# A change to a kernel

A Trainium2 kernel in Tile. Each change is traced through the code before it is run; then its result is given, and at the end why.

## The inputs

From the reference program:

~~~python
D_MODEL = 1024
BATCH = 1
SEQ = 256
DEPTH = 2
D_CONV_A = 512
CONV_A_WIDTH = 3
D_CONV_B = 512
CONV_B_WIDTH = 31
N_HEADS = 16
HEAD_DIM = 64
D_ATTN = N_HEADS * HEAD_DIM
BLOCK_Q = 128
N_GROUPS = 4
EXPERTS_PER_GROUP = 8
N_EXPERTS = N_GROUPS * EXPERTS_PER_GROUP
TOP_K = 2
D_EXPERT = 512
ROW_CHUNK = 256
LN_EPS = 1e-5
DEEPNORM_ALPHA = (2 * DEPTH) ** 0.25
DEEPNORM_BETA = (8 * DEPTH) ** -0.25
N_EVEN = (DEPTH + 1) // 2
N_ODD = DEPTH // 2
D_IN_EVEN = 3 * D_CONV_A + 2 * D_CONV_B
D_MIX_EVEN = D_CONV_A + D_CONV_B
RMS_EPS = 1e-6
ROPE_THETA = 500000.0
SSD_HEAD_DIM = 64
SSD_D_INNER = D_MODEL
SSD_HEADS = SSD_D_INNER // SSD_HEAD_DIM
SSD_GROUPS = 4
SSD_D_STATE = 128
SSD_CONV = 4
SSD_CHUNK = 256
SSD_CONV_DIM = SSD_D_INNER + 2 * SSD_GROUPS * SSD_D_STATE
DIL_PAIRS = ((128, 1), (512, 4), (2048, 16))
DIL_HEAD_DIM = 64
DIL_HEADS_PER_GROUP = 8
DIL_HEADS = DIL_HEADS_PER_GROUP * len(DIL_PAIRS)
DIL_QKV = DIL_HEADS * DIL_HEAD_DIM
MOBA_HEAD_DIM = 64
def setup_inputs(seed=0):
    out = dict(first_inputs(seed))
    for name, value in second_inputs(seed + 1).items():
        if name != "x":
            out[name + "_2"] = value
    return out
def setup_inputs(seed=0):
    import zlib
    import numpy as np
    out = dict(_drawn_inputs(seed))
    spreads = {}
    factors = {'even_conv_b_bias': 3.97,
     'even_norm_b_b': 7.411,
     'router_group_b': 8.0,
     'router_expert_b': 6.291,
     'even_conv_b_2': 6.188,
     'even_q_norm_2': 8.0,
     'even_k_norm_2': 8.0,
     'odd_norm_w_2': 5.751,
     'odd_q_norm_2': 8.0,
     'odd_k_norm_2': 8.0}
    for name, (base, spread) in spreads.items():
        noise = np.random.default_rng([zlib.crc32(name.encode()), seed]).standard_normal(out[name].shape)
        drawn = base * np.exp(spread * noise) if base else spread * noise
        out[name] = jnp.asarray(drawn.astype(out[name].dtype))
    for name, factor in factors.items():
        out[name] = (out[name] * factor).astype(out[name].dtype)
    return out
~~~

## The kernel

This version passes the check below. Parts that the changes do not touch are left out, as marked.

~~~python
from contextlib import ExitStack
import numpy as np
import concourse.bass as bass
import concourse.tile as tile
from concourse import mybir
from concourse.bass import ds
from concourse.masks import make_identity
F32 = mybir.dt.float32
F32R = mybir.dt.float32r
BF = mybir.dt.bfloat16
I32 = mybir.dt.int32
AF = mybir.ActivationFunctionType
OP = mybir.AluOpType
AX = mybir.AxisListType
ENG = mybir.EngineType
T = 256
D = 1024
KD = D // 128
DX = 512
NE = 32
CAP = 32
ALPHA = float(np.float32(4 ** 0.25))
LN_EPS = 1e-5
RMS_EPS = 1e-6
NEG = -1e30
SLAB = 2048
def _offsets(parts):
    table, o = {}, 0
    for nm, w in parts:
        table[nm] = (o, w)
        o += w
    return table, o
SMALL_A = _offsets([("conv_b", 124), ("conv_a", 12), ("conv_bias", 4), ("nb_g", 4), ("nb_b", 4)])
SMALL_B = _offsets([("wr", 2 * 8 * 40), ("br", 80), ("lncol", 4 * 16), ("norm_e", 8), ("norm_o", 8), ("ssd_norm", 8), ("cb2", 16),
                    ("cw2", 64), ("qkcol", 4), ("qk16", 64), ("dt_bias", 16), ("a_log", 16), ("d_skip", 8), ("wdt", 128), ("hm", 2),
                    ("cos", 16), ("sin", 16)])
RING_A, RING_B = 4, 8
RING_C, RING_D = (4, 4), (2, 2)
NDIAG = 8
PRIO = 1000
WARM = 8
def _dense_order():
    order = []
    def blocks(name, cols, rows=KD):
        for c in cols:
            for k0 in range(0, rows, 4):
                order.append((name, k0 * 128, c if isinstance(c, list) else [(c, 512)]))
    def pairs(name, rows=KD):
        for k0 in range(0, rows, 4):
            for c in (0, 512):
                order.append((name, k0 * 128, [(c, 512)]))
    blocks("even_w_in", [[(1536, 256), (2048, 256)], [(1792, 256), (2304, 256)], 512, 1024, 0])
    pairs("even_w_out")
    blocks("odd_w_qkv", range(0, 3072, 512))
    pairs("odd_w_o")
    blocks("even_w_in_2", [2048, 3088, 2560, 3600, 1024, 4112, 1536, 4624, 5136, 5648, 0] + [6160 + 512 * i for i in range(4)] + [512])
    pairs("even_w_out_2", 12)
    blocks("odd_w_in_2", [0, 1024, 512, 1536, 2048, 3072, 2560, 3584])
    pairs("odd_w_out_2")
    return order
DENSE = _dense_order()
def kernel_body(tc, A, out, stop=None):
    nc = tc.nc
    st = ExitStack()
    with st:
        _body(tc, nc, A, out, stop, st)
def _body(tc, nc, A, out, stop, st):
    PE, DVE, ACT, POOL, SP = nc.tensor, nc.vector, nc.scalar, nc.gpsimd, nc.sync
    const = st.enter_context(tc.tile_pool(name="const", bufs=1))
    mm_p = st.enter_context(tc.tile_pool(name="mm", bufs=4, space=bass.MemoryType.PSUM))
    tp_p = st.enter_context(tc.tile_pool(name="tp", bufs=2, space=bass.MemoryType.PSUM))
    def pool(name, bufs=1, side=None):
        return tc.tile_pool(name=name, bufs=bufs, reuse_waits="tile", **({"side": side} if side else {}))
    def mm(name="mm"):
        return [mm_p.tile([128, 512], F32, name=name, tag="mm") for _ in range(2)]
    def tp(name="tp", tag="tp"):
        if tag == "tp":
            tag = "tp%d" % (state["tp"] % 2)
            state["tp"] += 1
        return tp_p.tile([128, 512], F32, name=name, tag=tag)
    seq = []
    state = {"tp": 0, "issued": 0, "used": 0}
    tiles = {}
    rings = {}
    def open_ring(name, n, upto, side=None):
        ctx = ExitStack()
        rings[name] = (ctx.enter_context(pool("ring" + name, n, side)), n, upto, ctx, "slab")
    def close_ring(name):
        rings.pop(name)[3].close()
    def dense_slabs(n):
        for _ in range(n):
            i = sum(ap.tensor.name == A["dense"].tensor.name for ap in seq)
            seq.append(A["dense"][i].rearrange("p (k f) -> p k f", k=4))
    def moe_slabs(l):
        for g in range(NE // 4):
            for w, nk in ((A["expert_w_up"], KD), (A["expert_w_down"], DX // 128)):
                for k in range(nk):
                    for e in (4 * g, 4 * g + 2):
                        seq.append(w[l, e:e + 2, k * 128:(k + 1) * 128, :].rearrange("e p f -> p e f"))
    def issue_ahead(upto=None):
        while state["issued"] < (len(seq) if upto is None else upto):
            i = state["issued"]
            free = [r for r, (_, n, end, _, _) in rings.items()
                    if i < end and sum(1 for t in tiles.values() if t[1] == r) < n]
            if not free:
                break
            t = rings[free[0]][0].tile([128, SLAB], F32, name="slab", tag=rings[free[0]][4])
            ap = seq[i]
            v = t.rearrange("p (a f) -> p a f", a=ap.shape[1])
            for a in ((slice(0, 2), slice(2, 4)) if i == 0 else (slice(None),)):
                SP.dma_start(v[:, a], ap[:, a])
                if i == 0:
                    yield
            tiles[i] = (t, free[0])
            state["issued"] += 1
    def issue(upto=None):
        for _ in issue_ahead(upto):
            pass
    def next_slab():
        issue()
        i = state["used"]
        state["used"] += 1
        return tiles.pop(i)[0]
# ... lines 124 to 130 left out
    xn = const.tile([128, 2, D], F32, name="xn")
    smallA = const.tile([128, SMALL_A[1]], F32, name="smallA")
    smallB = const.tile([128, SMALL_B[1]], F32, name="smallB")
    keep = st.enter_context(tc.tile_pool(name="keep", bufs=1))
    def pair(nm, shape=(KD, T)):
        return (keep.tile([128] + list(shape), F32R, name=nm + "h", tag="xh"),
                keep.tile([128] + list(shape), F32R, name=nm + "l", tag="xl"))
    st.callback(lambda: [close_ring(r) for r in list(rings)[::-1]])
    open_ring("A", RING_A, 1 << 30)
    open_ring("B", RING_B, moe_ends[1])
    def sm(nm, i=None, n=1):
        t, table = (smallA, SMALL_A[0]) if nm in SMALL_A[0] else (smallB, SMALL_B[0])
        o, w = table[nm]
        return t[:, o:o + w] if i is None else t[:, o + i:o + i + n]
    ident = const.tile([128, 128], F32, name="ident")
    make_identity(nc, ident)
    ones = const.tile([128, 128], F32, name="ones")
    DVE.memset(ones, 1.0)
    diff = const.tile([128, 128], F32, name="diff")
    POOL.iota(diff, pattern=[[1, 128]], base=0, channel_multiplier=-1, allow_small_or_imprecise_dtypes=True)
    iota = const.tile([128, 128], F32, name="iota")
    POOL.iota(iota, pattern=[[1, 128]], base=0, channel_multiplier=0, allow_small_or_imprecise_dtypes=True)
    onesb = const.tile([128, 128], BF, name="onesb")
    DVE.memset(onesb, 1.0)
    before = const.tile([128, 128], BF, name="before")
    DVE.tensor_scalar(before, diff, 0.0, None, op0=OP.is_gt)
    beforef = const.tile([128, 32], F32, name="beforef")
    DVE.tensor_scalar(beforef, diff[:, 0:32], 0.0, None, op0=OP.is_gt)
    upto = const.tile([128, 128], F32, name="upto")
    DVE.tensor_scalar(upto, diff, 0.0, None, op0=OP.is_ge)
    mhalf = const.tile([128, 16], F32, name="mhalf")
    POOL.memset(mhalf, -0.5)
    epsc = const.tile([128, 2], F32, name="epsc")
    DVE.memset(epsc[:, 0:1], LN_EPS)
    DVE.memset(epsc[:, 1:2], RMS_EPS)
    def split(ap, hi, lo, scale=None):
        if scale is None:
            ACT.copy(hi, ap)
            DVE.tensor_sub(lo, ap, hi.bitcast(F32))
        else:
            ACT.activation(hi, ap, AF.Copy, scale=scale)
            DVE.scalar_tensor_tensor(lo, ap, scale, hi.bitcast(F32), op0=OP.mult, op1=OP.subtract)
    lo_eng = [DVE]
    def order(inst, after):
        tc.add_manual_dep(inst.ins, after.ins.name,
                          mybir.DependencyInfo(mybir.DependencyClass.NoSync, mybir.DependencyReason.DATA),
                          reason="table set")
    def silu(dst, x):
        ACT.activation(dst, x, AF.Tanh, scale=0.5)
        DVE.scalar_tensor_tensor(dst, dst, 1.0, x, op0=OP.add, op1=OP.mult)
    unit = [1, 5]
    def split_unit(pool, s, k):
        n, bufs = unit
        wh = pool.tile([128, n, 512], F32R, name="wh", tag="wh", bufs=bufs)
        wl = pool.tile([128, n, 512], F32R, name="wl", tag="wl", bufs=bufs)
        src = s[:, k * 512:(k + n) * 512].rearrange("p (k f) -> p k f", k=n)
        with tc.high_priority(offset=PRIO):
            i = ACT.copy(wh, src)
            eng = lo_eng.pop(0) if len(lo_eng) > 1 else lo_eng[0]
            j = eng.tensor_tensor(wl, src, wh.bitcast(F32), op=OP.subtract)
        return wh, wl, i, j
    def split_slab(pool):
        pre = state.pop("pre", None)
        s = None if pre else next_slab()
        for u in range(0, 4, unit[0]):
            wh, wl, _, _ = pre[u // unit[0]] if pre else split_unit(pool, s, u)
            yield u, wh, wl
    def block_T(pool, xh, xl, nk=KD):
        ps = [m.rearrange("p (c t) -> p c t", c=2) for m in mm()]
        for k0 in range(0, nk, 4):
            for k1, wh, wl in split_slab(pool):
                for c in range(4):
                    for k in range(unit[0]):
                        cs = slice(c * 128, (c + 1) * 128)
                        kk = k0 + k1 + k
                        first, last = kk == 0 and c % 2 == 0, kk == nk - 1 and c % 2 == 1
                        o = ps[c // 2][:, c % 2]
                        PE.matmul(o, wh[:, k, cs], xh[:, kk], start=first, stop=False, skip_group_check=True)
# ... lines 209 to 211 left out
    def half_N(pool, xh, xl, ps, k0, first, last, behind={}):
        for k1, wh, wl in split_slab(pool):
            for tt in range(2):
                ts = slice(tt * 128, (tt + 1) * 128)
                for k in range(unit[0]):
                    kk = k1 + k
                    i = PE.matmul(ps[tt], xh[:, k0 + kk, ts], wh[:, k], start=first and kk == 0, stop=False)
                    if k1 in behind and k == 0:
                        order(i, behind[k1])
                    PE.matmul(ps[tt], xh[:, k0 + kk, ts], wl[:, k], start=False, stop=False)
                    PE.matmul(ps[tt], xl[:, k0 + kk, ts], wh[:, k], start=False, stop=last and kk == 3)
    def head_N(pool, xh, xl):
        ps = mm()
        w = [h for _ in range(2) for h in split_slab(pool)]
        for tt in range(2):
            ts = slice(tt * 128, (tt + 1) * 128)
            for i, (_, wh, wl) in enumerate(w):
                for k in range(unit[0]):
                    kk = unit[0] * i + k
                    PE.matmul(ps[tt], xh[:, kk, ts], wh[:, k], start=kk == 0, stop=False)
                    PE.matmul(ps[tt], xh[:, kk, ts], wl[:, k], start=False, stop=False)
                    PE.matmul(ps[tt], xl[:, kk, ts], wh[:, k], start=False, stop=kk == KD - 1)
        return ps
    def block_N(pool, xh, xl, nk=KD):
        ps = mm()
        for k0 in range(0, nk, 4):
            half_N(pool, xh, xl, ps, k0, k0 == 0, k0 + 4 == nk)
        return ps
    rt = keep
    def ln_gb(pool, l, which, rows):
        ACT.dma_start(rows[0:8], A["lnrows"])
        gb = pool.tile([128, 2, D], F32, name="gb", tag="gb", bufs=1)
        for i in range(2):
            for h in range(2):
                p = tp()
                r = 2 * (2 * which + i) + l
                PE.matmul(p, ident[0:8, r:r + 1].to_broadcast([8, 128]), rows[0:8, h * 512:(h + 1) * 512],
                          start=True, stop=True)
                ACT.copy(gb[:, i, h * 512:(h + 1) * 512], p)
        return gb
    def ln_rows(pool, l, which, after):
        gb = pool.tile([128, 2, D], F32, name="gb", tag="gb", bufs=1)
        for i in range(2):
            r = 2 * (2 * which + i) + l
            order(ACT.dma_start(gb[:, i], A["lnrows"][r:r + 1].to_broadcast([128, D])), after)
        return gb
    def ln_col(l, which, k):
        return (sm("lncol", (2 * which) * 16 + l * 8 + k), sm("lncol", (2 * which + 1) * 16 + l * 8 + k))
    def ln_stats(tt, s):
        mv = rt.tile([128, 4], F32, name="mv%d" % tt)
        DVE.bn_aggr(mv[:, 0:2], s)
        DVE.tensor_scalar(mv[:, 2:3], mv[:, 1:2], LN_EPS, None, op0=OP.add)
        POOL.tensor_tensor(mv[:, 2:3], mv[:, 2:3], mhalf[:, 0:1], op=OP.pow)
        DVE.scalar_tensor_tensor(mv[:, 3:4], mv[:, 0:1], -1.0, mv[:, 2:3], op0=OP.mult, op1=OP.mult)
        return mv
    def ln_hat(tt, z, s, dst):
        mv = ln_stats(tt, s)
        DVE.tensor_scalar(dst[:, 512:1024], z[1], mv[:, 0:1], mv[:, 2:3], op0=OP.subtract, op1=OP.mult)
        ACT.activation(dst[:, 0:512], z[0], AF.Identity, scale=mv[:, 2:3], bias=mv[:, 3:4])
    def tail_N(pool, xh, xl, k0, m2, each):
        s = [next_slab() for _ in range(2)]
        n, bufs = unit
        todo = [(k, b) for k in range(0, 4, n) for b in range(2)]
        late = min(len(todo), bufs - bufs % 2)
        after = None
        def products(tt, k, b, w, after):
            ts = slice(tt * 128, (tt + 1) * 128)
            for j in range(n):
                kk = k0 + k + j
                mine = PE.matmul(m2[tt][b], xh[:, kk, ts], w[0][:, j], start=False, stop=False)
                if after:
                    order(mine, after)
                PE.matmul(m2[tt][b], xh[:, kk, ts], w[1][:, j], start=False, stop=False)
                after = PE.matmul(m2[tt][b], xl[:, kk, ts], w[0][:, j], start=False, stop=k + j == 3)
            return after
# ... lines 287 to 291 left out
        for tt in range(2):
            for k, b in sorted(w, key=lambda u: u[::-1]) if tt else w:
                last = products(tt, k, b, w[k, b], after)
                after = None
            after = last
            each(tt)
    def bc(ap, shape):
        return ap.to_broadcast(shape)
    def small(nm, *shape, dt=F32):
        return rt.tile([128] + list(shape), dt, name=nm)
# ... lines 302 to 315 left out
    def mix_end(l, pool, xh, xl, m2, zT, wg, wb):
        lg = small("lg", 2, 40)
        R = {nm: small("r_" + nm, *sh, dt=dt) for nm, sh, dt in (
            ("gm", (2, 8), F32), ("gi", (2, 8), mybir.dt.uint32), ("g1", (2, 4), F32), ("pr", (2, 4, 8), F32),
            ("el", (2, 8), F32), ("em", (2, 8), F32), ("ei", (2, 8), mybir.dt.uint32), ("e12", (2, 2, 8), F32),
            ("t8", (2, 8), F32), ("ab", (2, NE), BF), ("rk", (2, NE), F32))}
        R["lg"] = lg
        def each(tt):
            z = [xn[:, tt, 0:512], xn[:, tt, 512:1024]]
            s = small("bns%d" % tt, 2, 6)
            x = zT[tt]
# ... lines 327 to 360 left out
        xhat = keep.tile([128, 2, D], F32, name="xhat", tag="xh")
        for h in range(2):
            for tt, mv in enumerate(mvs):
                hs = slice(h * 512, (h + 1) * 512)
                ACT.activation(xhat[:, tt, hs], xn[:, tt, hs], AF.Identity, scale=mv[:, 2:3], bias=mv[:, 3:4])
        return R, xhat
    def ranks(R):
        rk, ab = R["rk"], R["ab"]
        q = tp()
        PE.matmul(q[:, 0:32], before, ab[:, 0], start=True, stop=True)
        PE.matmul(q[:, 32:64], onesb, ab[:, 0], start=True, stop=False)
        PE.matmul(q[:, 32:64], before, ab[:, 1], start=False, stop=True)
        DVE.tensor_add(rk, rk, q[:, 0:64].rearrange("p (a e) -> p a e", a=2))
        return rk
# ... lines 375 to 398 left out
    def chunks(ab):
# ... lines 400 to 408 left out
        PE.matmul(q[:, 32:64], bc(nch[0:32, 0:1], [32, 128]), beforef[0:32, 0:32], start=True, stop=True)
        ends = small("ends", 2, NE)
        DVE.tensor_copy(ends, q[:, 0:64].rearrange("p (a e) -> p a e", a=2))
        tot = small("tot", 2, dt=I32)
        DVE.tensor_copy(tot[:, 0:1], ends[:, 0, 31:32])
        ctr = small("ctr", 4)
        DVE.memset(ctr[:, 0:1], 0.0)
        return ends, tot, ctr
    def moe(l, R, xhat, gb0, right):
        with ExitStack() as ms:
# ... lines 419 to 422 left out
            def one_more(nm, where, tag):
                issue()
                rings[nm] = (where, 1, moe_ends[l], None, tag)
                issue()
                rings.pop(nm)
            one_more("F", keep, "xl")
            one_more("E", pe, "gb")
            def by_expert(ap, slots):
                return ap.rearrange("p (e s) -> p e s", s=CAP) if len(slots.shape) == 3 else ap
            def gather(slots, rank, xg):
                pm = pg.tile([128, 2, 128], F32, name="pm", tag="pm")
                for tt in range(2):
                    last = DVE.tensor_tensor(by_expert(pm[:, tt], slots), rank[tt], slots, op=OP.is_equal)
                for k0 in range(0, KD, 4):
                    q = tp()
                    for k in range(k0, k0 + 4):
                        for tt in range(2):
                            PE.matmul(q[:, (k - k0) * 128:(k - k0 + 1) * 128], xhat[:, tt, k * 128:(k + 1) * 128], pm[:, tt],
                                      start=k == k0 and tt == 0, stop=k == k0 + 3 and tt == 1, skip_group_check=True)
                    for k in range(k0, k0 + 4):
                        g, b = ln_col(l, 0, k)
                        src = q[:, (k - k0) * 128:(k - k0 + 1) * 128]
                        if k % 2 == 0:
                            ACT.activation(xg[:, k], src, AF.Identity, scale=g, bias=b)
                        else:
                            DVE.tensor_scalar(xg[:, k], src, g, b, op0=OP.mult, op1=OP.add)
                return pm, last
            def turn_back(pm, slots, wgt, back):
                pwm = pg.tile([128, 2, 128], F32, name="pwm", tag="pwm")
                for tt in range(2):
                    DVE.tensor_tensor(by_expert(pwm[:, tt], slots), by_expert(pm[:, tt], slots), wgt[tt], op=OP.mult)
                q = tp()
                for tt in range(2):
                    PE.transpose(q[:, tt * 128:(tt + 1) * 128], pwm[:, tt], ident)
                DVE.tensor_copy(back, q[:, 0:T])
                return back
            def keep_warm():
                w = mm_p.tile([128, 512], F32, name="warm", tag="mm")
                for x in (xn[:, 1, 512:640], xhat[:, 0, 0:128], xhat[:, 1, 896:1024]):
                    for _ in range(WARM):
                        PE.matmul(w[:, 0:128], ident, x, start=True, stop=True)
            slots = bc(iota[:, None, 0:CAP], [128, 4, CAP])
            def of_group(a, g):
                return [bc(a[:, tt, 4 * g:4 * g + 4, None], [128, 4, CAP]) for tt in range(2)]
            def gather_group(g):
                xg = pg.tile([128, KD, 128], F32, name="xg", tag="xg")
                return xg, *gather(slots, of_group(rk, g), xg)
            def back_group(g, pm):
                return turn_back(pm, slots, of_group(wf, g), pw.tile([128, T], F32, name="back", tag="back"))
            def act_and_turn(ps):
                s = p.tile([128, DX], F32, name="s", tag="s")
                silu(s, ps[0])
                DVE.scalar_tensor_tensor(s, s, 0.5, ps[1], op0=OP.mult, op1=OP.mult)
                q = tp()
                for k in range(4):
                    PE.transpose(q[:, k * 128:(k + 1) * 128], s[:, k * 128:(k + 1) * 128], ident)
                hT = p.tile([128, 4, 128], F32, name="hT", tag="hT")
                ACT.copy(hT, q.rearrange("p (k s) -> p k s", k=4))
                return hT
            def result(ps):
                y = p.tile([128, D], F32, name="y", tag="y")
                ACT.copy(y[:, 0:512], ps[0])
                DVE.tensor_copy(y[:, 512:1024], ps[1])
                return y
            def combine(ps, back):
                y = result(ps)
                for h in range(2):
                    for tt in range(2):
                        q = tp()
                        PE.matmul(q, back[:, tt * 128:(tt + 1) * 128], y[:, h * 512:(h + 1) * 512],
                                  start=True, stop=True)
                        d = xn[:, tt, h * 512:(h + 1) * 512]
                        DVE.tensor_add(d, d, q)
            def overflow(ends, tot, ctr):
                issue()
                nv = nc.values_load(tot[0:1, 0:1], min_val=0, max_val=16)
                idx = small("idx", 2, dt=I32)
                xgo = p.tile([128, KD, 128], F32, name="xgo", tag="y")
                with pool("over") as po, tc.For_i(0, nv):
                    i = ctr[:, 0:1]
                    oh = po.tile([128, 3, NE], F32, name="oh", bufs=1)
                    DVE.tensor_scalar(oh[:, 0], ends[:, 0], i, None, op0=OP.is_gt)
                    DVE.tensor_scalar(oh[:, 1], ends[:, 1], i, None, op0=OP.is_le)
                    DVE.tensor_mul(oh[:, 0], oh[:, 0], oh[:, 1])
                    DVE.tensor_mul(oh[:, 1], oh[:, 0], iota[:, 0:NE])
                    DVE.tensor_mul(oh[:, 2], oh[:, 0], ends[:, 1])
                    es = po.tile([128, 4], F32, name="es", bufs=1)
                    DVE.tensor_reduce(es[:, 0:2], oh[:, 1:3], axis=AX.X, op=OP.add)
                    DVE.tensor_copy(idx[:, 0:1], es[:, 0:1])
                    DVE.tensor_sub(es[:, 2:3], i, es[:, 1:2])
                    DVE.tensor_scalar(es[:, 2:3], es[:, 2:3], 128.0, float(CAP), op0=OP.mult, op1=OP.add)
                    rw = po.tile([128, 2, 2, NE], F32, name="rw", bufs=1)
                    for tt in range(2):
                        DVE.tensor_mul(rw[:, tt, 0], rk[:, tt], oh[:, 0])
                        DVE.tensor_mul(rw[:, tt, 1], wf[:, tt], oh[:, 0])
                    r2 = po.tile([128, 2, 2], F32, name="r2", bufs=1)
                    DVE.tensor_reduce(r2, rw, axis=AX.X, op=OP.add)
                    DVE.tensor_scalar(r2[:, :, 0], r2[:, :, 0], es[:, 2:3], None, op0=OP.subtract)
                    pm, _ = gather(iota, [bc(r2[:, tt, 0:1], [128, 128]) for tt in range(2)], xgo)
                    back = turn_back(pm, iota, [bc(r2[:, tt, 1:2], [128, 128]) for tt in range(2)],
                                     po.tile([128, T], F32, name="backo", bufs=1))
                    e = nc.values_load(idx[0:1, 0:1], engines=(ENG.SP,), min_val=0, max_val=NE - 1)
                    def product(src, lhs, nk):
                        ps = mm()
                        for k in range(nk):
                            for h in range(2):
                                w = p.tile([128, DX], F32, name="ow", tag="s")
                                o = slice(h * 512, (h + 1) * 512)
                                SP.dma_start(w, src[l, ds(e, 1), k * 128:(k + 1) * 128, o].rearrange("e p f -> p (e f)"))
                                PE.matmul(ps[h], lhs[:, k], w, start=k == 0, stop=k == nk - 1)
                        return ps
                    hT = act_and_turn(product(A["expert_w_up"], xgo, KD))
                    combine(product(A["expert_w_down"], hT, 4), back)
                    DVE.tensor_scalar(ctr[:, 0:1], ctr[:, 0:1], 1.0, None, op0=OP.add)
            def experts(lhs, nk):
                ps = mm()
                for k in range(nk):
                    w = [next_slab().rearrange("p (e f) -> p e f", e=2) for _ in range(2)]
                    for h in range(2):
                        for e in range(4):
                            PE.matmul(ps[h][32 * e:32 * e + 32],
                                      lhs[:, k, 32 * e:32 * e + 32], w[e // 2][:, e % 2, h * 512:(h + 1) * 512],
                                      start=k == 0, stop=k == nk - 1)
                return ps
            rk = ranks(R)
            xg, pm, picked = gather_group(0)
            keep_warm()
            wf = weights_of(R)
            back = back_group(0, pm)
            over = chunks(R["ab"])
            for tt in range(2):
                order(DVE.scalar_tensor_tensor(xn[:, tt], xhat[:, tt], ALPHA, gb0[:, 0], op0=OP.mult, op1=OP.mult), picked)
                DVE.scalar_tensor_tensor(xn[:, tt], gb0[:, 1], ALPHA, xn[:, tt], op0=OP.mult, op1=OP.add)
            for g in range(NE // 4):
                if g == NE // 8:
                    gb = ln_gb(pe, l, 1, p.tile([128, D], F32, name="lnr", tag="y"))
                up = experts(xg, KD)
                if g < NE // 4 - 1:
                    xg, pm, _ = gather_group(g + 1)
                    nxt = back_group(g + 1, pm)
                hT = act_and_turn(up)
                if g < NE // 4 - 1:
                    combine(experts(hT, 4), back)
                    back = nxt
                if g == 0:
                    overflow(*over)
            q = [[tp(tag="tp%d" % h) for h in range(2)] for tt in range(2)]
            for tt in range(2):
                for h in range(2):
                    PE.matmul(q[tt][h], ident, xn[:, tt, h * 512:(h + 1) * 512], start=True, stop=False)
            y = result(experts(hT, 4))
            for tt in range(2):
                s = small("bns%d" % tt, 2, 6)
                for h in range(2):
                    PE.matmul(q[tt][h], back[:, tt * 128:(tt + 1) * 128], y[:, h * 512:(h + 1) * 512],
                              start=False, stop=True)
                    DVE.bn_stats(s[:, h], q[tt][h])
                ln_hat(tt, q[tt], s, xn[:, tt])
        return gb
    def presplit(pool):
        slab = next_slab()
        state["pre"] = [split_unit(pool, slab, k) for k in range(0, 4, unit[0])]
        return state["pre"]
    def scale_T(pool, l, gb, pre, weights=None):
# ... lines 587 to 591 left out
        for k0 in range(0, KD, 2):
            t = tp()
            for k in range(2):
                for tt in range(2):
                    PE.transpose(t[:, k * 256 + tt * 128:k * 256 + (tt + 1) * 128],
                                 xn[:, tt, (k0 + k) * 128:(k0 + k + 1) * 128], ident)
            for k in range(2):
                g, b = [gw[:, i, k0 + k:k0 + k + 1] for i in range(2)] if weights else ln_col(l, 1, k0 + k)
                src = t[:, k * 256:(k + 1) * 256]
                i = ACT.activation(xh[:, k0 + k], src, AF.Identity, scale=g, bias=b)
                x = pool.tile([128, T], F32, name="x", tag="x")
                j = DVE.tensor_scalar(x, src, g, b, op0=OP.mult, op1=OP.add)
                DVE.tensor_sub(xl[:, k0 + k], x, xh[:, k0 + k].bitcast(F32))
                if k0 + k in (1, 3):
                    order(i, pre[(k0 + k) // unit[0]][2])
                    order(j, pre[(k0 + k) // unit[0]][3])
        for tt in range(2):
            POOL.tensor_tensor(xn[:, tt], xn[:, tt], gb[:, 0], op=OP.mult)
            POOL.tensor_tensor(xn[:, tt], xn[:, tt], gb[:, 1], op=OP.add)
        return xh, xl
    rr = small("rr", 2)
    def rms_root(tt, scratch):
        ss = small("ss%d" % tt, 1)
        ACT.activation(scratch, xn[:, tt], AF.Square, accum_out=ss)
        DVE.tensor_scalar(ss, ss, 1.0 / D, RMS_EPS, op0=OP.mult, op1=OP.add)
        POOL.tensor_tensor(rr[:, tt:tt + 1], ss, mhalf[:, 0:1], op=OP.pow)
    def roots(pool):
        rb = pool.tile([128, T], F32, name="rb")
        dg = pool.tile([128, 2, 128], F32, name="dg", tag="sc", bufs=NSC)
        for tt in range(2):
            DVE.tensor_scalar(dg[:, tt], ident, rr[:, tt:tt + 1], None, op0=OP.mult)
        q = tp()
        PE.matmul(q[:, 0:T], ones, dg.rearrange("p a t -> p (a t)"), start=True, stop=True)
        ACT.copy(rb, q[:, 0:T])
        return rb
    def turn(tt, hh, hl, nm):
        ts = slice(tt * 128, (tt + 1) * 128)
        for k0 in (0, 4):
            p = tp()
            for k in range(4):
                PE.transpose(p[:, k * 128:(k + 1) * 128], xn[:, tt, (k0 + k) * 128:(k0 + k + 1) * 128], ident)
            for k in range(4):
                split(p[:, k * 128:(k + 1) * 128], hh[:, k0 + k, ts], hl[:, k0 + k, ts], scale=sm(nm, k0 + k))
    def silu_rows(pool, d, ps, rb):
        DVE.tensor_tensor(d, ps, rb[:, None, :].to_broadcast([128, 2, T]), op=OP.mult)
        t = pool.tile([128, 2, T], F32, name="th", tag="sq")
        ACT.activation(t, d, AF.Tanh, scale=0.5)
        DVE.scalar_tensor_tensor(d, t, 1.0, d, op0=OP.add, op1=OP.mult)
    def finish(src):
        for tt in range(2):
            SP.dma_start(out[0, tt * 128:(tt + 1) * 128, :], src[:, tt])
    with pool("p0w", 2) as pw, pool("p0x") as px, pool("p0g") as pg, pool("p0") as p, ExitStack() as es:
        pr = es.enter_context(pool("p0r", side="right"))
        xT = px.tile([128, KD, T], F32, name="xT", tag="xT")
        xh, xl = pair("x")
        xTd = A["xT"]
        SP.dma_start(xT[:, 0:2], xTd[:, 0:2])
        parts = issue_ahead(1)
        next(parts)
        SP.dma_start(xT[:, 2:4], xTd[:, 2:4])
        for _ in parts:
            pass
        SP.dma_start(xT[:, 4:8], xTd[:, 4:8])
        issue(2)
        SP.dma_start(smallA, A["smallA"])
        issue(4)
        for k in range(0, KD, 2):
            split(xT[:, k:k + 2], xh[:, k:k + 2], xl[:, k:k + 2])
        sg = p.tile([128, 4, T], F32, name="sg", tag="sg")
        val = pr.tile([128, 4, T], F32, name="val")
        gpad = pr.tile([128, 4, 30 + T], F32, name="gpad")
        cpad = pr.tile([128, 4, 2 + T], F32, name="cpad")
        POOL.memset(gpad[:, :, 0:30], 0.0)
        POOL.memset(cpad[:, :, 0:2], 0.0)
        oned = p.tile([128, 128], F32, name="oned")
        POOL.memset(oned, 1.0 / 512)
        taps = pr.tile([128, 124], F32, name="taps")
        diag = pr.tile([128, 2 * NDIAG, 128], F32, name="diag")
        both = px.tile([128, 8, T], F32, name="both", tag="xT")
        cb, ya = both[:, 0:4], both[:, 4:8]
        def gates(b):
            ps = block_T(pw, xh, xl)
            c = slice(2 * b, 2 * b + 2)
            ACT.activation(sg[:, c], ps[1], AF.Tanh, scale=0.5)
            DVE.scalar_tensor_tensor(gpad[:, c, 30:30 + T], sg[:, c], 1.0, ps[0], op0=OP.add, op1=OP.mult)
        def tap(c, j):
            DVE.scalar_tensor_tensor(cb[:, c], gpad[:, c, j:j + T], taps[:, j * 4 + c:j * 4 + c + 1], cb[:, c],
                                     op0=OP.mult, op1=OP.add)
        def taps_of(cs, j0):
            return [lambda c=c, j=j: tap(c, j) for j in range(j0, 31) for c in cs]
        def run(todo, n):
            for f in todo[:n]:
                f()
            del todo[:n]
# ... lines 686 to 696 left out
        gates(1)
        SP.dma_start(smallB, A["smallB"])
        SP.dma_start(xn, A["x"].rearrange("a (b p) d -> p (a b) d", p=128))
        q = tp()
        for c in range(2):
            for j in range(NDIAG):
                PE.matmul(q[:, c * 256:c * 256 + T], diag[:, c * NDIAG + j], gpad[:, 2 + c, j:j + T],
                          start=c == 0 and j == 0, stop=c == 1 and j == NDIAG - 1, skip_group_check=True)
        for c in range(2):
            ACT.activation(cb[:, 2 + c], q[:, c * 256:c * 256 + T], AF.Identity, bias=sm("conv_bias", 2 + c))
        todo += taps_of((2, 3), NDIAG)
        run(todo, 28)
        ps = block_T(pw, xh, xl)
# ... lines 710 to 712 left out
        ps = block_T(pw, xh, xl)
        for i in range(2):
            DVE.tensor_mul(cpad[:, 2 * i:2 * i + 2, 2:2 + T], val[:, 2 * i:2 * i + 2], ps[i])
        for c in range(4):
            for j in range(3):
                w = sm("conv_a", j * 4 + c)
                if j == 0:
                    ACT.activation(ya[:, c], cpad[:, c, 0:T], AF.Copy, scale=w)
                else:
                    DVE.scalar_tensor_tensor(ya[:, c], cpad[:, c, j:j + T], w, ya[:, c], op0=OP.mult, op1=OP.add)
        run(todo, 15)
        ps = block_T(pw, xh, xl)
# ... lines 725 to 734 left out
        hg = p.tile([128, 8], F32, name="hg")
# ... lines 736 to 740 left out
        sq = p.tile([128, 4, T], F32, name="sq", tag="sg")
# ... lines 742 to 747 left out
        rs = p.tile([128, 2], F32, name="rs")
# ... lines 749 to 758 left out
        u = p.tile([128, 4, T], F32, name="u", tag="sg")
        for c in (0, 2):
            DVE.tensor_tensor(cb[:, c:c + 2], cb[:, c:c + 2], q[:, None, 0:T].to_broadcast([128, 2, T]), op=OP.mult)
            for c in (c, c + 1):
# ... lines 763 to 765 left out
                split(u[:, c], mh[:, 4 + c], ml[:, 4 + c], scale=0.5)
        m2 = [mm(), mm()]
        for b in range(2):
            half_N(pw, mh, ml, [m2[tt][b] for tt in range(2)], 0, True, False,
                   {0: root} if b else {2: var})
        zT = [q.tile([128, KD, 128], F32, name="zT", tag=tag) for q, tag in ((p, "sg"), (px, "xT"))]
        routed = mix_end(0, pw, mh, ml, m2, zT, wg, wb)
# ... lines 773 to 778 left out
    with pool("p1w", 2) as pw, ExitStack() as es:
# ... lines 780 to 787 left out
        qT = p.tile([128, KD, T], F32, name="qT")
        kT = p.tile([128, KD, T], F32, name="kT")
        v = p.tile([128, 2, D], F32, name="v")
# ... lines 791 to 801 left out
        mask = p.tile([128, 384], F32, name="mask")
# ... lines 803 to 805 left out
        ntri = p.tile([128, 128], F32, name="ntri")
        DVE.tensor_scalar(ntri, diff, 0.0, -1.0, op0=OP.is_le, op1=OP.mult)
        nones = p.tile([128, 128], F32, name="nones")
        DVE.memset(nones, -1.0)
        av = {}
        NW = 4
        def weigh(c):
# ... lines 813 to 818 left out
            z = p.tile([128, 2, 384], F32, name="z", tag="z", bufs=NW)
            for j in range(2):
                DVE.tensor_add(z[:, j], q[j][:, 0:384], mask)
            e = p.tile([128, 2, 384], F32, name="e", tag="e", bufs=2)
# ... lines 823 to 827 left out
        def later(c):
            z, e = av[c]
            for j in range(2):
                q = tp(tag="tp1")
                PE.matmul(q[:, 0:384], ntri, e[:, j], start=True, stop=False, skip_group_check=True)
                PE.matmul(q[:, 128:256], nones, e[:, j, 256:384], start=False, stop=True, skip_group_check=True)
                DVE.tensor_add(z[:, j], z[:, j], q[:, 0:384])
            ACT.activation(z, z, AF.Exp)
            av[c] = z
        def mix(c):
            q = tp(tag="tp1")
            hs = [slice(128 * c + 64 * j, 128 * c + 64 * j + 64) for j in range(2)]
            js = [slice(64 * j, 64 * j + 64) for j in range(2)]
            for j in range(2):
                PE.matmul(q[js[j], 0:256], v[:, 0, hs[j]], av[c][:, j, 0:256], start=True, stop=False, skip_group_check=True)
            for j in range(2):
                PE.matmul(q[js[j], 128:256], v[:, 1, hs[j]], av[c][:, j, 256:384], start=False, stop=True, skip_group_check=True)
            split(q[:, 0:256], oh[:, c], ol[:, c])
# ... lines 846 to 865 left out
        zT = [p.tile([128, KD, 128], F32, name="zT%d" % tt) for tt in range(2)]
# ... lines 867 to 877 left out
    def qk_tables(pool, which):
        tabs = []
        for i in range(2):
            wcol = pool.tile([128, 1], F32, name="wcol%d" % i)
# ... lines 882 to 885 left out
            cw = pool.tile([128, 2, 16], F32, name="cw%d" % i)
            sw = pool.tile([128, 2, 16], F32, name="sw%d" % i)
# ... lines 888 to 895 left out
    def qk_block(pool, ps, tab, dst, b):
        wcol, cw, sw = tab
        for tt in range(2):
            n = pool.tile([128, 8, 64], F32, name="n", tag="n")
            ACT.activation(n, ps[tt].rearrange("p (h d) -> p h d", d=64), AF.Copy, scale=rr[:, tt:tt + 1])
            sq = pool.tile([128, 512], F32, name="sq", tag="sq")
            ACT.activation(sq, ps[tt], AF.Square, scale=rr[:, tt:tt + 1])
            r = pool.tile([128, 8], F32, name="r", tag="r")
# ... lines 904 to 907 left out
            ra = pool.tile([128, 8, 16], F32, name="ra", tag="ra")
            rb = pool.tile([128, 8, 16], F32, name="rb", tag="rb")
# ... lines 910 to 918 left out
    QC = ((0, slice(0, 128)), (1, slice(128, 384)))
    def softmax(pool, groups, masks, qT, kT, c, j):
        ng = len(groups)
        js = slice(64 * j, 64 * j + 64)
        sc = pool.tile([128, ng, 384], F32, name="sc", tag="sc", bufs=NSC)
        mx = pool.tile([128, 2, 4], F32, name="mx", tag="mx", bufs=3)
# ... lines 925 to 931 left out
        nm = pool.tile([128, 2], F32, name="nm", tag="nm", bufs=3)
        den = pool.tile([128, 2], F32, name="den", tag="den", bufs=3)
# ... lines 934 to 940 left out
    def weighted(pool, groups, sc, v, po):
        js = [slice(64 * j, 64 * j + 64) for j in range(2)]
        for g, cc in enumerate(groups):
            pT = pool.tile([128, 2, 384], F32, name="pT", tag="pT", bufs=2)
# ... lines 945 to 955 left out
    def gated(pool, po, gate, hi, lo):
        o = pool.tile([128, T], F32, name="o", tag="cv")
        DVE.scalar_tensor_tensor(o, gate, 0.5, po[:, 0:T], op0=OP.mult, op1=OP.mult)
        split(o, hi, lo)
    NSC = 3
    def distances(pool):
        tmp = pool.tile([128, 5, 384], F32, name="tmp", tag="wide")
        dd = tmp[:, 0].bitcast(I32)
        POOL.iota(dd[:, 0:128], pattern=[[-1, 128]], base=0, channel_multiplier=1)
        POOL.iota(dd[:, 128:384], pattern=[[-1, 256]], base=128, channel_multiplier=1)
        df = tmp[:, 1]
        DVE.tensor_copy(df, dd)
        return dd, df, tmp
    pws = st.enter_context(pool("p23"))
    with ExitStack() as es:
# ... lines 971 to 976 left out
        for tt in range(2):
            rms_root(tt, pw.tile([128, D], F32, name="hs", tag="sc", bufs=NSC))
# ... lines 979 to 984 left out
        xb = p.tile([128, 16, 3 + T], F32, name="xb", tag="xb")
        POOL.memset(xb[:, :, 0:3], 0.0)
        def conv(b):
            ps = block_T(pws, hh, hl)
            for c in range(4):
                ct = 4 * b + c
                DVE.tensor_mul(xb[:, ct, 3:3 + T], ps[c // 2][:, c % 2], rb)
                cv = pw.tile([128, T], F32, name="cv", tag="cv")
                ACT.activation(cv, xb[:, ct, 0:T], AF.Identity, scale=sm("cw2", ct), bias=sm("cb2", ct))
                for j in range(1, 4):
                    DVE.scalar_tensor_tensor(cv, xb[:, ct, j:j + T], sm("cw2", 16 * j + ct), cv, op0=OP.mult, op1=OP.add)
                silu(xb[:, ct, 3:3 + T], cv)
        def xbc(ct, t0=0, t1=T):
            return xb[:, ct, 3 + t0:3 + t1]
        tabs = qk_tables(p, 0)
        qT = p.tile([128, 12, T], F32, name="qT")
        kT = p.tile([128, 12, T], F32, name="kT")
        yT = p.tile([128, KD, T], F32, name="yT")
        cbm = p.tile([128, 4, 384], F32, name="cbm", tag="cbm")
        def products():
            m01 = pw.tile([128, 384], F32, name="m01", tag="sc", bufs=NSC)
            DVE.tensor_scalar(m01[:, 0:128], upto, 0.25, None, op0=OP.mult)
            DVE.memset(m01[:, 128:256], 0.25)
            DVE.tensor_copy(m01[:, 256:384], m01[:, 0:128])
            for g in range(4):
                q = tp()
                PE.matmul(q[:, 0:256], xbc(8 + g, 0, 128), xbc(12 + g), start=True, stop=True)
                PE.matmul(q[:, 256:384], xbc(8 + g, 128, 256), xbc(12 + g, 128, 256), start=True, stop=True)
                DVE.tensor_mul(cbm[:, g], q[:, 0:384], m01)
        def scan(c):
            m = pw.tile([128, 2, 384], F32, name="m", tag="sc", bufs=NSC)
# ... lines 1016 to 1030 left out
        def scan_gate(b):
            ps = block_T(pws, hh, hl)
            y = yT[:, 4 * b:4 * b + 4]
            for c in (0, 2):
                z = p.tile([128, 2, T], F32, name="z", tag="zz")
                silu_rows(pw, z, ps[c // 2], rb)
                DVE.scalar_tensor_tensor(y[:, c:c + 2], z, 0.5, y[:, c:c + 2], op0=OP.mult, op1=OP.mult)
            rstd = p.tile([128, 2, T], F32, name="rstd", tag="rq")
            q = tp()
            for i in range(2):
                sq = pw.tile([128, 2, T], F32, name="sq", tag="sq")
# ... lines 1042 to 1048 left out
        def make_masks():
            dd, df, tmp = distances(p)
            masks = p.tile([128, 3, 384], F32, name="masks", tag="cbm")
# ... lines 1052 to 1065 left out
        def qk(i, b):
            qk_block(pw, block_N(pws, hh, hl), tabs[i], (qT, kT)[i], b)
# ... lines 1068 to 1070 left out
        dt = p.tile([128, 2, 16], F32, name="dt")
        da = p.tile([128, 2, 16], F32, name="da")
        acs = p.tile([128, 2, 16], F32, name="acs")
        al = p.tile([128, 16], F32, name="al")
        o, _ = SMALL_B[0]["wdt"]
        wdt = smallB[:, o:o + 128]
        wd = pw.tile([128, KD, 32], F32R, name="wd", tag="n")
# ... lines 1078 to 1082 left out
        dtT = pw.tile([128, T], F32, name="dtT", tag="cv")
# ... lines 1084 to 1106 left out
        acT = p.tile([48, T], F32R, name="acT", tag="rq")
        pick = p.tile([48, 16], F32R, name="pick")
# ... lines 1109 to 1113 left out
        hdt = p.tile([128, 2, 16], F32, name="hdt")
        DVE.tensor_scalar(hdt, dt, 0.5, None, op0=OP.mult)
        hskip = p.tile([128, 8], F32, name="hskip")
        DVE.tensor_scalar(hskip, sm("d_skip"), 0.5, None, op0=OP.mult)
        xdt = p.tile([128, 2, D], F32, name="xdt", tag="wide")
        def values(b):
            for tt in range(2):
                q = tp()
                for c in range(4):
                    PE.transpose(q[:, c * 128:(c + 1) * 128], xbc(4 * b + c, tt * 128, (tt + 1) * 128), ident)
                DVE.tensor_tensor(xdt[:, tt, b * 512:(b + 1) * 512].rearrange("p (h d) -> p h d", d=64),
                                  q.rearrange("p (h d) -> p h d", d=64),
                                  hdt[:, tt, 8 * b:8 * b + 8, None].to_broadcast([128, 8, 64]), op=OP.mult)
# ... lines 1127 to 1141 left out
        v = p.tile([128, 2, 1536], F32, name="v", tag="xb")
        o = p.tile([128, 2, 4, T], F32R, name="o", tag="wide")
# ... lines 1144 to 1146 left out
        def ahead(n):
            for c, j in todo[:n]:
                scs[c, j] = softmax(pw, [c, 4 + c, 8 + c], masks, qT, kT, c, j)
            del todo[:n]
        def attend(c, n):
            po = tp(tag="tp1")
            weighted(pw, [c, 4 + c, 8 + c], [scs[c, j] for j in range(2)], v, po)
            ahead(n)
            return po
        def pass_gate(c, po):
            gated(pw, po, gt[:, c], oh[:, c], ol[:, c])
# ... lines 1158 to 1163 left out
        gt = p.tile([128, 4, T], F32, name="gt")
        ps = block_T(pws, hh, hl)
# ... lines 1166 to 1182 left out
        def each(tt):
            for h in range(2):
                o = slice(h * 512, (h + 1) * 512)
                DVE.tensor_add(xn[:, tt, o], xn[:, tt, o], m2[tt][h])
            turn(tt, hh, hl, "norm_o")
            rms_root(tt, p.tile([128, D], F32, name="hs", tag="cbm"))
# ... lines 1189 to 1191 left out
    with pool("p3") as p, pool("p3w", 2) as pw:
        NSC = 8
        qT = p.tile([128, KD, T], F32, name="qT")
        kT = p.tile([128, KD, T], F32, name="kT")
        ps = head_N(pws, hh, hl)
# ... lines 1197 to 1203 left out
        masks = p.tile([128, 1, 384], F32, name="masks")
        DVE.tensor_scalar(masks[:, 0], df, 0.0, NEG, op0=OP.is_lt, op1=OP.mult)
        v = p.tile([128, 2, D], F32, name="v")
        gt = p.tile([128, KD, T], F32, name="gt")
        oh = p.tile([128, KD, T], F32R, name="oh")
        ol = p.tile([128, KD, T], F32R, name="ol")
        todo = [(c, j) for c in range(KD) for j in range(2)]
        scs = {}
        def ahead(n):
            for c, j in todo[:n]:
                scs[c, j] = softmax(pw, [c], masks, qT, kT, c, j)
            del todo[:n]
# ... lines 1216 to 1231 left out
        def each(tt):
            for h in range(2):
                o = slice(h * 512, (h + 1) * 512)
                DVE.tensor_add(xn[:, tt, o], xn[:, tt, o], m2[tt][h])
                SP.dma_start(out[0, tt * 128:(tt + 1) * 128, o], xn[:, tt, o])
        tail_N(pws, oh, ol, 4, m2, each)
_BIG = ['x', 'expert_w_up', 'expert_w_down']
_OUTS = [((1, 256, 1024), 'float32')]
def _layout(inputs):
    f = np.float32
    I = {k: np.asarray(v) for k, v in inputs.items()}
    def cols(a):
        a = np.asarray(a).reshape(-1, a.shape[-1] // 128, 128)
        return a.transpose(2, 0, 1).reshape(128, -1)
    def rows(a):
        return np.broadcast_to(np.asarray(a).reshape(1, -1), (128, a.size))
    inv = (f(5e5) ** (-np.arange(8, dtype=f) * f(2.0) / f(16))).astype(f)
    ang = (np.arange(T, dtype=f)[:, None] * inv[None, :]).astype(f)
    def tok(a):
        return a.reshape(2, 128, 8).transpose(1, 0, 2).reshape(128, 16).astype(f)
# ... lines 1252 to 1283 left out
def kernel(**inputs):
# ... lines 1285 to 1290 left out
    for name, a in _layout(inputs).items():
        arrays[f"in_{name}_dram"] = a
        aps[name] = nc.dram_tensor(f"in_{name}_dram", a.shape, _mybir.dt.from_np(a.dtype), kind="ExternalInput").ap()
    shape, dtype = _OUTS[0]
    out = nc.dram_tensor("out_0_dram", shape, _mybir.dt.from_np(np.dtype(dtype)), kind="ExternalOutput").ap()
# ... lines 1296 to 1300 left out
~~~

## The check

Each version is built for the chip and then run in the instruction-level simulator with its race detector on. The run must end, and the outputs must be finite and agree with the reference within bounds. A version can fail by a data race, a semaphore race, a deadlock, NaN or inf, wrong values, a read of memory that it has not written, or a refusal by the build. The simulator fills memory that was never written with NaN and refuses most reads of bytes that still belong to an earlier tile. Tile gives a tile its slot at its first write; tiles of one tag take their slots in the order in which the code first writes them, while other ready work may be reordered; a deadlock over slots is found when the kernel is built.

## Change 1, to the kernel above

~~~diff
--- before.py
+++ after.py
@@ -38,7 +38,8 @@
 RING_C, RING_D = (4, 4), (2, 2)
 NDIAG = 8
 PRIO = 1000
-WARM = 8
+WARM = 6
+EARLY = 0
 def _dense_order():
     order = []
     def blocks(name, cols, rows=KD):
@@ -458,7 +459,7 @@
                 return back
             def keep_warm():
                 w = mm_p.tile([128, 512], F32, name="warm", tag="mm")
-                for x in (xn[:, 1, 512:640], xhat[:, 0, 0:128], xhat[:, 1, 896:1024]):
+                for x in (xhat[:, 0, 0:128], xhat[:, 1, 896:1024]):
                     for _ in range(WARM):
                         PE.matmul(w[:, 0:128], ident, x, start=True, stop=True)
             slots = bc(iota[:, None, 0:CAP], [128, 4, CAP])
@@ -534,7 +535,7 @@
                     hT = act_and_turn(product(A["expert_w_up"], xgo, KD))
                     combine(product(A["expert_w_down"], hT, 4), back)
                     DVE.tensor_scalar(ctr[:, 0:1], ctr[:, 0:1], 1.0, None, op0=OP.add)
-            def experts(lhs, nk):
+            def experts(lhs, nk, beside=None):
                 ps = mm()
                 for k in range(nk):
                     w = [next_slab().rearrange("p (e f) -> p e f", e=2) for _ in range(2)]
@@ -543,6 +544,8 @@
                             PE.matmul(ps[h][32 * e:32 * e + 32],
                                       lhs[:, k, 32 * e:32 * e + 32], w[e // 2][:, e % 2, h * 512:(h + 1) * 512],
                                       start=k == 0, stop=k == nk - 1)
+                    if k == EARLY and beside:
+                        beside()
                 return ps
             rk = ranks(R)
             xg, pm, picked = gather_group(0)
@@ -556,7 +559,7 @@
             for g in range(NE // 4):
                 if g == NE // 8:
                     gb = ln_gb(pe, l, 1, p.tile([128, D], F32, name="lnr", tag="y"))
-                up = experts(xg, KD)
+                up = experts(xg, KD, lambda: overflow(*over) if g == 0 else None)
                 if g < NE // 4 - 1:
                     xg, pm, _ = gather_group(g + 1)
                     nxt = back_group(g + 1, pm)
@@ -564,8 +567,6 @@
                 if g < NE // 4 - 1:
                     combine(experts(hT, 4), back)
                     back = nxt
-                if g == 0:
-                    overflow(*over)
             q = [[tp(tag="tp%d" % h) for h in range(2)] for tt in range(2)]
             for tt in range(2):
                 for h in range(2):
~~~

### Trace

1. The diff, hunk by hunk.
 - Constants: `WARM` goes from 8 to 6 and `EARLY = 0` is new.
 - `keep_warm`: the operand `xn[:, 1, 512:640]` is dropped, leaving two `xhat` slices. It touches one PSUM tile of tag "mm".
 - `experts` signature: a new argument `beside=None`.
 - `experts` body: after the matmuls of `k == EARLY`, `beside()` is called while both `ps` banks hold open accumulations.
 - Group loop: the up product gets `lambda: overflow(*over) if g == 0 else None`.
 - The old call after `combine` is removed. `overflow` uses tags "mm", "tp0"/"tp1", "y", "s", "hT", "pm", "pwm", the pool "over", `ctr`, `idx`, `xn`, and the ring slots through `issue()`.

2. `keep_warm`. The matmuls fall from 3·8 = 24 to 2·6 = 12, all into `w[:, 0:128]` with `start=True, stop=True`. No line reads `w`. `xhat` is written by `ACT.activation(xhat[:, tt, hs], ...)` in `mix_end`, before `ranks(R)`. The dropped operand also removes a PE read of `xn` ahead of the DVE write `DVE.scalar_tensor_tensor(xn[:, tt], xhat[:, tt], ...)`. Does anything else hang on that wait? The write's inputs are `xhat` and `gb0`; the earlier ACT reads of `xn` in `mix_end` are separate accesses that Tile tracks itself. Nothing else depended on the PE read.

3. The lambda. It parses as `lambda: (overflow(*over) if g == 0 else None)`. `g` belongs to `moe`; the `g, b = ln_col(...)` in `gather` is local to `gather`. The call happens inside the same trip, so g = 0 runs it and g = 1..7 yield None. `over = chunks(R["ab"])` precedes the loop. The down products pass no `beside`. At k = 0 it fires once; at k = 1..7 the test `k == EARLY` is false.

4. PSUM slots: can the loop's products deadlock against the held up banks? `mm_p` has bufs=4. `warm` takes one slot and is released after its last matmul. The up `ps` takes two slots at the first writes of k = 0 and keeps them past the loop. Inside `For_i`, the first `product` takes the remaining two, one of which may be `warm`'s. The second `product` calls `mm()` again, and all four slots are then spoken for.
 The two loop tiles are last read by `silu(s, ps[0])` and `DVE.scalar_tensor_tensor(s, s, 0.5, ps[1], ...)`. Those reads depend only on the first product. The second product's first matmul needs `hT`, which comes after them anyway. Tile allocates from whatever slots are free rather than by a fixed rotation, so the second product receives the two just released. A rotation by index would have pointed at the up banks, but that is not the allocation described. On the next trip, the second product's tiles have been read by `result`, and the back edge is a full barrier. Demand peaks at four, so there is no cycle.

5. Is the open accumulation disturbed? At k = 0 each of the 4 column strips of `ps[0]` and `ps[1]` is written with `start=True`; k = 1..7 add with `start=False`. The Trainium skill's PSUM page states that `first_mm` clears written-bits only over its own 2 KiB bank and the quadrants it writes, and that VectorE/ScalarE writes change no bits.
 The loop's starts land in its own "mm" banks and in the "tp" banks. A [128, 512] fp32 tile is 2048 bytes, exactly one bank; 4 "mm" plus 2·2 "tp" is all 8. No instruction in the loop targets the two up banks. The partial sums and bits survive zero, one or sixteen trips. Evacuation in `act_and_turn(up)` still follows k = 7.

6. Slabs across the loop. At k = 0, two `next_slab()` calls pop two tiles; the second call's `issue()` may trace a DMA into the first's slot ahead of the matmuls that read it. It waits for the release, and the 8 matmuls of k = 0 are all traced before `beside()`. `overflow` opens with `issue()`, which refills the second popped slot on the same terms. So every slab DMA ahead of the loop waits only on work ahead of the loop. SP can then reach the loop's `SP.dma_start(w, ...)`. No popped slab has a reader both unissued and beyond the loop, because k = 1 pops its own two afterwards.

7. Data read by the moved `overflow`. `rk` comes from `ranks`, `wf` from `weights_of(R)`, and `ends, tot, ctr` from `chunks`, all ahead of the group loop. `xhat` still feeds `gather_group` up to g = 6, so it is live. The destination of `combine`, `xn`, is already scaled by the two DVE ops per `tt` that set ALPHA times the normalised rows. Overflow now adds before group 0's combine instead of after; both are additions into `xn`, so only rounding moves. `xg` of group 0 is live over the loop, but the loop writes `xgo`, tag "y", and not tag "xg".

8. SBUF tags inside the loop. Pool sizes are on the lines left out near the top of `moe`.
 - "y": the loop's `xgo` and the tile of `result` take it, exactly the demand at the old place. No tile outside the loop holds "y" at the new place, since group 0's `result` comes later and `lnr` at g = 4.
 - "s" and "hT": nothing outside holds them, as group 0's `act_and_turn` is later.
 - "pm" and "pwm": group 0's were last read in `back_group(0, pm)`, before the loop. Group 1's are now first written after the loop.
 - "back": group 0's stays live, and the loop uses `backo` from "over".
 Outside demand is equal or smaller at the new place. `pool("over")` opens with the same pools beneath it, so space does not grow.

9. The "tp" tags: one trip draws 2 (gather) + 1 (turn_back) + 1 (act_and_turn) + 4 (combine) = 8, an even count, so the alternation is unchanged afterwards. No "tp" tile is held when the loop is entered: `chunks` copies out of its `q` in `ends`. The explicit tp0/tp1 tiles come only after g = 7.

10. Engines of the moved code: the instructions are the same as at the old place. Before the loop PE now has the k = 0 matmuls, and after it k = 1. PE order plus Tile's waits on `xg` and the slabs cover both.

11. Weighing. No certain fault has appeared. The riskiest access is the second `product`'s `mm()` inside the loop while `up` holds two of four banks. It is closed by `act_and_turn` reading out the first product's pair before the second product's operand exists, with slots taken from the free pool. Some risk remains in slot handling for a tile held across a dynamic loop and in the unseen pool sizes. The forecast is that the version passes.

Verdict before the run: it passes the check (chance of passing: 86 in 100).

### Result

The version deadlocked.

~~~text
DeadlockException: Deadlock detected!
Tile ctr_4869 (needed by I-4870, InstMemset from kernel.py::416) is waiting for a slot of tag 'ctr' (without tag= or offset=, a tile's tag is its name) of pool 'keep' (bufs=1); all of that tag's slots are held by ctr_1499.
Tile slab_1855 (needed by I-1856, InstDMACopy from kernel.py::112) is waiting for a slot of tag 'slab' (without tag= or offset=, a tile's tag is its name) of pool 'ringD' (bufs=2); all of that tag's slots are held by slab_1399, slab_1401.
Tile mm_1616 (needed by I-1538, BassTileLoopBlock from kernel.py::502) is waiting for a slot of tag 'mm' (without tag= or offset=, a tile's tag is its name) of pool 'mm' (bufs=4); only 2 of that tag's slots are held (by mm_1505, mm_1506), but this control-flow block can't start until as many are free as its body uses.
Tile slab_1940 (needed by I-1941, InstDMACopy from kernel.py::112) is waiting for a slot of tag 'slab' (without tag= or offset=, a tile's tag is its name) of pool 'ringC' (bufs=4); all of that tag's slots are held by slab_1756, slab_1766, slab_1768, slab_1778.
Tile slab_1887 (needed by I-1888, InstDMACopy from kernel.py::112) is waiting for a slot of tag 'slab' (without tag= or offset=, a tile's tag is its name) of pool 'ringB' (bufs=8); all of that tag's slots are held by slab_1720, slab_1730, slab_1732, slab_1742, slab_1744, slab_1754, slab_1780, slab_1790.
Tile slab_1875 (needed by I-1876, InstDMACopy from kernel.py::112) is waiting for a slot of tag 'slab' (without tag= or offset=, a tile's tag is its name) of pool 'ringA' (bufs=4); all of that tag's slots are held by slab_1507, slab_1517, slab_1792, slab_1853.
If the tiles on a line above must be live at the same time, raise bufs= for their tag or give some of them another tag.
  line 1297, in kernel: with _tile.TileContext(nc, schedule_with_timeline_sim=True) as tc:
~~~

## Trying a fix

The message says that the loop block I-4870's list names at line 502, I-1538, waits for tag 'mm' (bufs=4), two slots being held by mm_1505 and mm_1506: the block starts only when as many are free as its body uses. The body calls `mm()` in each of its two `product` calls, four tiles, while calling `beside()` inside `experts` keeps `up`'s pair. That pair is released by `act_and_turn(up)`, whose `s` shares tag "s" with the body's tiles and whose transposes use "tp" tags, all later in order than the loop. The slab lines and ctr_4869 are likely queued behind this. A repair must cut the body to two 'mm' tiles. The second `product` can use one tile of each "tp" tag: both tags are already drawn in the body, and `result` empties the pair before `combine` draws more.

~~~diff
--- before.py
+++ after.py
@@ -524,6 +524,5 @@
                                      po.tile([128, T], F32, name="backo", bufs=1))
                     e = nc.values_load(idx[0:1, 0:1], engines=(ENG.SP,), min_val=0, max_val=NE - 1)
-                    def product(src, lhs, nk):
-                        ps = mm()
+                    def product(src, lhs, nk, ps):
                         for k in range(nk):
                             for h in range(2):
@@ -533,6 +532,6 @@
                                 PE.matmul(ps[h], lhs[:, k], w, start=k == 0, stop=k == nk - 1)
                         return ps
-                    hT = act_and_turn(product(A["expert_w_up"], xgo, KD))
-                    combine(product(A["expert_w_down"], hT, 4), back)
+                    hT = act_and_turn(product(A["expert_w_up"], xgo, KD, mm()))
+                    combine(product(A["expert_w_down"], hT, 4, [tp() for _ in range(2)]), back)
                     DVE.tensor_scalar(ctr[:, 0:1], ctr[:, 0:1], 1.0, None, op0=OP.add)
             def experts(lhs, nk, beside=None):
~~~

The body now names two 'mm' tiles, which fit beside `up`'s two once `warm` is released. It draws ten "tp" tiles instead of eight, still even and five per tag; each waits only for readers earlier in the body, and no "tp" tile is held at entry. Every tile remains one full bank. The remaining risk is a second block-wide slot demand, likely in the left-out pools, or a fault of accumulations held open across a loop. Chance of passing: 84 in 100.

The patched version passed the check.

The run confirms that a body with one `mm()` pair fits beside `up`; it was not run on a chip. The patch cures the fault for the check and keeps all of change 1, but the second product's sums now compete for the "tp" slots. In the first paragraph of this section, "the loop block I-4870's list names" is false: I-4870 is the `InstMemset` waiting for `ctr_4869`; the loop block is I-1538. That a repair "must cut the body to two 'mm' tiles" holds only while the call stays where `up`'s pair is held: with the call at its old place the original kernel passes with four, though moving it back would undo the change. The patch gives the slabs and `ctr` no more slots, and it passes, so those lines needed no repair of their own; the run does not show the order in which they came to wait.

## Why change 1 failed

The rule is the message's own: a control-flow block "can't start until as many are free as its body uses". It prints no count for the body. The code gives four tiles in two calls, and the passing run with two agrees. Slots released inside the body therefore did not cover its need at entry.

Before the change, `overflow` followed `act_and_turn(up)` and `combine`, so both pairs had been read out and four slots could be free.

On a chip. The build stops while the instructions are being ordered, so no program exists and nothing reaches a chip.

The trace in hindsight. Step 4 reached the right place and closed it wrongly. From its claim that slots come from "whatever slots are free" it concluded that "the second product receives the two just released" and that "Demand peaks at four". It assumed, without a supporting line, that a slot released inside the body counts towards the body's own need before the loop starts. Its remark that "all four slots are then spoken for" already described the shortage.

Step 11 repeated the false closure, though it did name this access as the riskiest. Step 8 compared outside demand at both places for the SBUF tags only; for "mm" it had risen from none to two. The patched version leaves the call where change 1 put it and lowers only the body's "mm" tiles, so the place was tenable once that count fitted.

To carry over. When a dynamic Tile loop is moved to a place where tiles are still held, count for each tag none of whose held tiles the body uses the tiles that the body first writes, also those made before it, up to the tag's `bufs`, without crediting reuse inside the body below that, and compare the count with the slots free at entry. The cap is needed: each trip makes four tiles of "tp0" and four of "tp1" in two slots each, and the original kernel passes. A holder whose last reader stands after the loop, and writes a tile of a tag that the loop writes first, cannot free its slot for it.
